# A change to a kernel

A Trainium2 kernel in Tile. Each change is traced through the code before it is run; then its result is given, and at the end why.

## The inputs

From the reference program:

~~~python
D_MODEL = 2048
BATCH = 1
SEQ = 256
DEPTH = 2
N_MIXERS = 2
N_META = 16
FNET_GROUPS = 8
SSD_EXPAND = 2
D_INNER = SSD_EXPAND * D_MODEL
SSD_HEAD_DIM = 64
SSD_HEADS = D_INNER // SSD_HEAD_DIM
SSD_GROUPS = 8
SSD_STATE = 128
CONV_WIDTH = 5
CHUNK = 256
GN = SSD_GROUPS * SSD_STATE
CONV_DIM = D_INNER + 2 * GN
D_IN_PROJ = D_INNER + CONV_DIM + 2 * SSD_HEADS
D_FF = (((8 * D_MODEL + 2) // 3 + 255) // 256) * 256
N_FNET = (DEPTH + 1) // 2
N_SSD = DEPTH // 2
EPS = 1e-6
kernel_name = "hybrid_fnet_ssd_meta_encoder"
_drawn_inputs = setup_inputs
def setup_inputs(seed: int = 0) -> dict:
    key = jax.random.key(seed)
    ks = jax.random.split(key, 18)
    f32 = jnp.float32
    nrm = lambda k, shape, s: jax.random.normal(k, shape, f32) * s
    dt0 = jnp.exp(jax.random.uniform(ks[9], (N_SSD, 2, SSD_HEADS), f32, math.log(1e-3), math.log(1e-1)))
    return {
        "x": nrm(ks[0], (BATCH, SEQ, D_MODEL), 1.0),
        "meta_tokens": nrm(ks[1], (N_META, D_MODEL), 1.0),
        "norm_mix_w": 1.0 + nrm(ks[2], (DEPTH, D_MODEL), 0.02),
        "norm_ffn_w": 1.0 + nrm(ks[3], (DEPTH, D_MODEL), 0.02),
        "norm_final_w": 1.0 + nrm(ks[4], (D_MODEL,), 0.02),
        "fnet_w_out": nrm(ks[5], (N_FNET, D_MODEL, D_MODEL), D_MODEL ** -0.5),
        "ssd_w_in": nrm(ks[6], (N_SSD, D_MODEL, D_IN_PROJ), D_MODEL ** -0.5),
        "ssd_conv_w": nrm(ks[7], (N_SSD, CONV_WIDTH, CONV_DIM), CONV_WIDTH ** -0.5),
        "ssd_conv_b": nrm(ks[8], (N_SSD, CONV_DIM), 0.01),
        "ssd_dt_bias": dt0 + jnp.log(-jnp.expm1(-dt0)),
        "ssd_a_log": jnp.log(jax.random.uniform(ks[10], (N_SSD, 2, SSD_HEADS), f32, 1.0, 16.0)),
        "ssd_d": 1.0 + nrm(ks[11], (N_SSD, SSD_HEADS), 0.02),
        "ssd_norm_w": 1.0 + nrm(ks[12], (N_SSD, D_INNER), 0.02),
        "ssd_w_out": nrm(ks[13], (N_SSD, D_INNER, D_MODEL), D_INNER ** -0.5),
        "ffn_w_gate": nrm(ks[14], (DEPTH, D_MODEL, D_FF), D_MODEL ** -0.5),
        "ffn_w_up": nrm(ks[15], (DEPTH, D_MODEL, D_FF), D_MODEL ** -0.5),
        "ffn_w_down": nrm(ks[16], (DEPTH, D_FF, D_MODEL), D_FF ** -0.5),
    }
def setup_inputs(seed=0):
    import zlib
    import numpy as np
    out = dict(_drawn_inputs(seed))
    spreads = {}
    factors = {'norm_ffn_w': 3.086,
     'norm_final_w': 2.862,
     'ssd_conv_b': 5.805,
     'ssd_d': 8.0,
     'ssd_norm_w': 4.537}
    for name, (base, spread) in spreads.items():
        noise = np.random.default_rng([zlib.crc32(name.encode()), seed]).standard_normal(out[name].shape)
        drawn = base * np.exp(spread * noise) if base else spread * noise
        out[name] = __import__('jax').numpy.asarray(drawn.astype(out[name].dtype))
    for name, factor in factors.items():
        out[name] = (out[name] * factor).astype(out[name].dtype)
    return out
~~~

## The kernel

This version passes the check below. Parts that the changes do not touch are left out, as marked.

~~~python
from contextlib import ExitStack
import numpy as np
import concourse.bacc as bacc
import concourse.bass as bass
import concourse.tile as tile
from concourse import mybir
from concourse._compat import with_exitstack
from concourse.bass_utils import run_bass_kernel_spmd
F32 = mybir.dt.float32
F32R = mybir.dt.float32r
I32 = mybir.dt.int32
AF = mybir.ActivationFunctionType
ALU = mybir.AluOpType
PSUM = bass.MemoryType.PSUM
DRAM = bass.MemoryType.DRAM
P = 128
D = 2048
NB = D // P
NM = 16
KM = 64 + NM
S = 256
L = NM + S
FG = 8
FD = D // FG
NK = L // 2 + 1
DI = 4096
HD = 64
H = 64
G = 8
HG = H // G
NST = 128
DFF = 5632
NF = DFF // P
EPS = 1e-6
CA = (NM, NM + P)
CB = (NM + P, L)
XC, BC, CC = 0, DI, DI + G * NST
NRAW, NSP = 3, 4
RUN = 1024
LINE = 128
LP = 320
HC = 8
NEG = -1.0e30
@with_exitstack
def encoder(ctx: ExitStack, tc: tile.TileContext, I, out):
    nc = tc.nc
    V, SC, GP, PE = nc.vector, nc.scalar, nc.gpsimd, nc.tensor
    const = ctx.enter_context(tc.tile_pool(name="const", bufs=1))
    wpool = ctx.enter_context(tc.tile_pool(name="wpool", bufs=1))
    npool = ctx.enter_context(tc.tile_pool(name="npool", bufs=1))
    pmm = ctx.enter_context(tc.tile_pool(name="pmm", bufs=4, space=PSUM))
    ptp = ctx.enter_context(tc.tile_pool(name="ptp", bufs=4, space=PSUM))
    dram = ctx.enter_context(tc.tile_pool(name="dram", bufs=1, space=DRAM))
    def mmtile():
        return pmm.tile([P, 512], F32, tag="mm", name="mm")
    def tptile():
        return ptp.tile([P, 512], F32, tag="tp", name="tp")
    const.tile([P, LINE - 32], F32, name="pad")
    hT = const.tile([P, NB, L], F32, name="hT")
    g2 = const.tile([P, 2 * NB * LP], F32R, name="g2")
# ... lines 61 to 63 left out
    ident = const.tile([P, P], F32, name="ident")
    ones = const.tile([P, P], F32, name="ones")
    cols = const.tile([P, 4 * P], F32, name="cols")
    def col(i):
        return cols[:, i : i + 1]
    def wmix(i, b):
        return col(i * NB + b)
    def wffn(i, b):
        return col(32 + i * NB + b)
    def weights(src, k0, nk, c0, ncol, place=16, first=None):
        w = wpool.tile([P, nk, ncol], F32, tag="w", name="w", bufs=NRAW)
        k1 = RUN // ncol
        nc.sync.dma_start(w.rearrange("p (u k) c -> p u (k c)", k=k1),
                          src[k0 // k1 : (k0 + nk) // k1, c0 // ncol].rearrange("u p x -> p u x"))
        parts = []
        n = min(nk, RUN // ncol)
        for k in range(0, nk, n):
            ks = slice(k, k + n)
            at, gap = (place if first is None or k else first), 0
            if place is None:
                at, gap = 16 * ((k0 + k) % 4), 16
            wh, wl = (wpool.tile([P, RUN + LINE // 2], F32R, tag=t, name=t, bufs=NSP)[:, at : at + n * (gap + ncol)]
                      .rearrange("p (k c) -> p k c", c=gap + ncol)[:, :, gap:] for t in ("wh", "wl"))
            with tc.high_priority(offset=70):
                SC.copy(wh, w[:, ks, :])
                V.tensor_tensor(out=wl, in0=w[:, ks, :], in1=wh.bitcast(F32), op=ALU.subtract)
            parts.append((wh, wl))
        return parts
    def mm3(ps, lhs, rhs, start, stop):
        PE.matmul(ps, lhs[0], rhs[0], start=start, stop=False)
        PE.matmul(ps, lhs[0], rhs[1], start=False, stop=False)
        PE.matmul(ps, lhs[1], rhs[0], start=False, stop=stop)
    def wsl(u, k, c0=0, n=P):
        each = u[0][0].shape[1]
        return tuple(x[:, k % each, c0 : c0 + n] for x in u[k // each])
    gh1, gl1 = (x.rearrange("p b t -> p (b t)")[:, : NB * S].rearrange("p (b t) -> p b t", t=S) for x in (gh, gl))
    def gsl(k, a, b=L, wide=False):
        if wide:
            return ghw[:, k, a:b], glw[:, k, a:b]
        if (a, b) == (NM, L):
            return gh1[:, k, :], gl1[:, k, :]
        return gh[:, k, a:b], gl[:, k, a:b]
    def gemm_in(src, c0, lo, wide=False, turn=False):
        n = L - lo
        place = 48 if n == S else 16 if wide or n < L else None
        pss = [mmtile(), mmtile()]
        for k0 in (0, 8):
            u = weights(src, k0, 8, c0, 256, place, 0 if turn and k0 == 0 else None)
            for k in range(8):
                for j in range(2):
                    mm3(pss[j][:, :n], wsl(u, k, j * P), gsl(k0 + k, lo, L, wide), k0 + k == 0, k0 + k == NB - 1)
        return pss
    def rsqrt(pool, x, n, tag):
        yi = pool.tile([P, n], I32, tag=tag + "i", name=tag + "i")
        t = pool.tile([P, n], F32, tag=tag + "t", name=tag + "t")
        y = pool.tile([P, n], F32, tag=tag + "y", name=tag + "y")
        V.tensor_scalar(out=yi, in0=x.bitcast(I32), scalar1=1, scalar2=None, op0=ALU.logical_shift_right)
        V.tensor_scalar(out=y.bitcast(I32), in0=yi, scalar1=-1.0, scalar2=float(0x5F3759DF),
                        op0=ALU.mult, op1=ALU.add)
        for it in range(3):
            V.tensor_tensor(out=t, in0=y, in1=y, op=ALU.mult)
            V.scalar_tensor_tensor(out=t, in0=t, scalar=-0.5, in1=x, op0=ALU.mult, op1=ALU.mult)
            V.scalar_tensor_tensor(out=y, in0=t, scalar=1.5, in1=y, op0=ALU.add, op1=ALU.mult)
        return y
    rbc = npool.tile([P, L], F32, name="rbc")
    ssq = npool.tile([P, L], F32, name="ssq")
    npool.tile([P, L], F32, tag="sq", name="sq", bufs=1)
    npool.tile([P, L], I32, tag="nyi", name="nyi")
    npool.tile([P, LINE // 2], F32, name="pad2")
    def norm_block(b, wcol, lo, wide=False):
        high, low = gsl(b, lo, L, wide)
        SC.activation(high, hT[:, b, lo:], AF.Identity, bias=0.0, scale=wcol)
        V.scalar_tensor_tensor(out=low, in0=hT[:, b, lo:], scalar=wcol,
                               in1=high.bitcast(F32), op0=ALU.mult, op1=ALU.subtract)
        if b == 0:
            SC.activation(ssq[:, lo:], hT[:, b, lo:], AF.Square)
        else:
            sq = npool.tile([P, L], F32, tag="sq", name="sq", bufs=1)
            SC.activation(sq[:, lo:], hT[:, b, lo:], AF.Square)
            GP.tensor_tensor(out=ssq[:, lo:], in0=ssq[:, lo:], in1=sq[:, lo:], op=ALU.add)
    def norm_scale(lo):
        ps = tptile()
        PE.matmul(ps[:, : L - lo], ones, ssq[:, lo:], start=True, stop=True)
        x = npool.tile([P, L], F32, tag="sq", name="nx", bufs=1)
        V.tensor_scalar(out=x[:, lo:], in0=ps[:, : L - lo], scalar1=1.0 / D, scalar2=EPS,
                        op0=ALU.mult, op1=ALU.add)
        yi = npool.tile([P, L], I32, tag="nyi", name="nyi")
        t = npool.tile([P, L], F32, tag="nyi", name="nt")
        y = rbc
        V.tensor_scalar(out=yi[:, lo:], in0=x[:, lo:].bitcast(I32), scalar1=1, scalar2=None,
                        op0=ALU.logical_shift_right)
        V.tensor_scalar(out=y[:, lo:].bitcast(I32), in0=yi[:, lo:], scalar1=-1.0, scalar2=float(0x5F3759DF),
                        op0=ALU.mult, op1=ALU.add)
# ... lines 157 to 162 left out
    with ExitStack() as fx:
        early = fx.enter_context(tc.tile_pool(name="early", bufs=1))
        x = early.tile([P, 2, D], F32, name="x")
        xm = early.tile([KM, D], F32, name="xm")
        feat = early.tile([P, 2, 2, FD], F32, name="feat")
        rows = early.tile([P, 4, P], F32, name="rows")
        xm3 = early.tile([KM, D], F32R, name="xm3")
        fth = early.tile([P, 2, 2, FD], F32R, name="fth")
        ftl = early.tile([P, 2, 2, FD], F32R, name="ftl")
        fh = early.tile([P, NB, L], F32R, name="fh")
        fl = early.tile([P, NB, L], F32R, name="fl")
        tok = (ssq, npool.tile([P, L], F32, tag="sq", name="tok1", bufs=1))
        tokM = rbc[:KM]
        tm3 = spare[:KM, :L]
        th = early.tile([P, 2, L], F32R, name="th")
        tl = early.tile([P, 2, L], F32R, name="tl")
        xh = fh.rearrange("p b t -> p (b t)")[:, : 2 * D].rearrange("p (c d) -> p c d", c=2)
        xl = fl.rearrange("p b t -> p (b t)")[:, : 2 * D].rearrange("p (c d) -> p c d", c=2)
        xin = I["x"][0]
        GP.memset(xm, 0.0)
        V.memset(ones, 1.0)
        SC.dma_start(ident, I["c_ident"])
        for q in range(4):
            nc.sync.dma_start(x[:, 0, q * 512 : (q + 1) * 512], xin[0:P, q * 512 : (q + 1) * 512])
        for i in range(3):
            nc.sync.dma_start(xm[32 * i : 32 * i + NM, :], I["meta_tokens"])
        for q in range(4):
            nc.sync.dma_start(x[:, 1, q * 512 : (q + 1) * 512], xin[P : 2 * P, q * 512 : (q + 1) * 512])
        nc.sync.dma_start(rows, I["vectors"].rearrange("(i r) p -> r i p", r=P))
        for c in range(2):
            nc.sync.dma_start(tok[c], I["c_tok"][:, c])
        nc.sync.dma_start(tokM, I["c_tokm"])
        nc.sync.dma_start(feat, I["c_feat"])
        def high(c, qs):
            SC.copy(xh[:, c, qs], x[:, c, qs])
            GP.tensor_tensor(out=xl[:, c, qs], in0=x[:, c, qs], in1=xh[:, c, qs].bitcast(F32), op=ALU.subtract)
        def highM(qs):
            SC.copy(xm3[:, qs], xm[:, qs])
            GP.tensor_tensor(out=xm3[64:KM, qs], in0=xm[64:KM, qs], in1=xm3[64:KM, qs].bitcast(F32), op=ALU.subtract)
        def transposes(c, q):
            ps = tptile()
            for j in range(4):
                b = 4 * q + j
                PE.transpose(ps[:, j * P : (j + 1) * P], x[:, c, b * P : (b + 1) * P], ident)
            return ps
        def residual(c, q, ps):
            lo = (CA, CB)[c][0]
            SC.copy(hT[:, 4 * q : 4 * q + 4, lo : lo + P], ps.rearrange("p (b t) -> p b t", t=P))
        quarters = [slice(q * 512, (q + 1) * 512) for q in range(4)]
        ms3 = early.tile([P, 3], F32, name="ms3")
        bst = early.tile([P, 2, 4, 6], F32, name="bst")
        mv = early.tile([P, 2, 2], F32, name="mv")
        ssm = early.tile([P, 1], F32, name="ssm")
        V.memset(ms3, 1.0)
        def mean_square(c):
            V.bn_aggr(out=mv[:, c, :], in_=bst[:, c])
            V.scalar_tensor_tensor(out=ms3[:, c : c + 1], in0=mv[:, c, 0:1], scalar=mv[:, c, 0:1],
                                   in1=mv[:, c, 1:2], op0=ALU.mult, op1=ALU.add)
        def table(c, r):
            SC.activation(th[:, c, :], tok[c], AF.Identity, bias=0.0, scale=r)
            V.scalar_tensor_tensor(out=tl[:, c, :], in0=tok[c], scalar=r, in1=th[:, c, :].bitcast(F32),
                                   op0=ALU.mult, op1=ALU.subtract)
        with tc.manual_schedule():
            pss = []
            for q, qs in enumerate(quarters):
                V.bn_stats(out=bst[:, 0, q, :], in_=x[:, 0, qs])
                pss.append(transposes(0, q))
                high(0, qs)
            mean_square(0)
            V.tensor_scalar(out=ms3[:, 0:1], in0=ms3[:, 0:1], scalar1=EPS, scalar2=None, op0=ALU.add)
            rA = rsqrt(early, ms3[:, 0:1], 1, "rA")
            residual(0, 0, pss[0])
            residual(0, 1, pss[1])
            SC.activation(gl.rearrange("p b t -> p (b t)")[:KM, :D], xm, AF.Square, accum_out=ssm[:KM])
            residual(0, 2, pss[2])
            residual(0, 3, pss[3])
            ps = mmtile()
            for b in range(NB):
                PE.transpose(ps[:, b * NM : (b + 1) * NM], xm[:NM, b * P : (b + 1) * P], ident[:NM, :NM])
            SC.copy(hT[:, :, 0:NM], ps[:, : NB * NM].rearrange("p (b t) -> p b t", t=NM))
            pss = []
            for q, qs in enumerate(quarters):
                V.bn_stats(out=bst[:, 1, q, :], in_=x[:, 1, qs])
                pss.append(transposes(1, q))
            high(1, quarters[0])
            residual(1, 0, pss[0])
            residual(1, 1, pss[1])
            ps = mmtile()
            for i in range(4):
                PE.transpose(ps[:, i * P : (i + 1) * P], rows[:, i, :], ident)
            mean_square(1)
            V.tensor_scalar(out=ms3[:KM, 2:3], in0=ssm[:KM], scalar1=1.0 / D, scalar2=None, op0=ALU.mult)
            V.tensor_scalar(out=ms3[:, 1:3], in0=ms3[:, 1:3], scalar1=EPS, scalar2=None, op0=ALU.add)
            table(0, rA)
            rB = rsqrt(early, ms3[:, 1:3], 2, "rB")
            highM(quarters[0])
            SC.copy(cols, ps)
            residual(1, 2, pss[2])
            residual(1, 3, pss[3])
            table(1, rB[:, 0:1])
            SC.activation(tm3, tokM, AF.Identity, bias=0.0, scale=rB[:KM, 1:2])
            V.scalar_tensor_tensor(out=tm3[32 : 32 + NM, :], in0=tokM[32 : 32 + NM, :],
                                   scalar=rB[32 : 32 + NM, 1:2], in1=tm3[32 : 32 + NM, :].bitcast(F32),
                                   op0=ALU.mult, op1=ALU.subtract)
            high(1, quarters[1])
            highM(quarters[1])
            for b0, nb in ((0, 8), (8, 4), (12, 4)):
                bl = range(b0, b0 + nb)
                pss = [mmtile() if b % 2 else tptile() for b in bl]
                for c in range(2):
                    for b, ps in zip(bl, pss):
                        bs = slice(b * P, (b + 1) * P)
                        mm3(ps[:, :L], (xh[:, c, bs], xl[:, c, bs]), (th[:, c, :], tl[:, c, :]), c == 0, False)
                        if c == 1:
                            PE.matmul(ps[:, :L], xm3[:, bs], tm3, start=False, stop=True)
                for b, ps in zip(bl, pss):
                    if b in (0, 4):
                        high(1, quarters[b // 4 + 2])
                        highM(quarters[b // 4 + 2])
                    if b == 8:
                        SC.copy(fth, feat)
                        V.tensor_tensor(out=ftl, in0=feat, in1=fth.bitcast(F32), op=ALU.subtract)
                    SC.activation(gh[:, b, :], ps[:, :L], AF.Identity, bias=0.0, scale=wmix(0, b))
                    V.scalar_tensor_tensor(out=gl[:, b, :], in0=ps[:, :L], scalar=wmix(0, b),
                                           in1=gh[:, b, :].bitcast(F32), op0=ALU.mult, op1=ALU.subtract)
        vh4 = gh.rearrange("p (u b) k -> p u b k", b=2)
        vl4 = gl.rearrange("p (u b) k -> p u b k", b=2)
        fh4 = fh.rearrange("p (u b) t -> p u b t", b=2)
        fl4 = fl.rearrange("p (u b) t -> p u b t", b=2)
        for g0, ng in ((0, 3), (3, 3), (6, 2)):
            gs = slice(g0, g0 + ng)
            for j in range(2):
                js = slice(j * P, (j + 1) * P)
                pa, pb = mmtile(), mmtile()
                for i, (pi, ks) in enumerate(((pa, slice(0, NK + 1)), (pb, slice(NK - 1, L)))):
                    for kb in range(2):
                        mm3(pi[:, : ng * (ks.stop - ks.start)], (fth[:, i, kb, js], ftl[:, i, kb, js]),
                            (vh4[:, gs, kb, ks], vl4[:, gs, kb, ks]), kb == 0, kb == 1)
                room = x[:, j, :]
                sb = room[:, : ng * (NK - 2)].rearrange("p (u k) -> p u k", k=NK - 2)
                f = room[:, 512 : 512 + ng * L].rearrange("p (u t) -> p u t", t=L)
                pav = pa[:, : ng * (NK + 1)].rearrange("p (u k) -> p u k", k=NK + 1)
                SC.copy(sb, pb[:, : ng * (NK - 1)].rearrange("p (u k) -> p u k", k=NK - 1)[:, :, 1:])
                SC.copy(f[:, :, 0 : NK : NK - 1], pav[:, :, 0 : NK : NK - 1])
                V.tensor_tensor(out=f[:, :, 1 : NK - 1], in0=pav[:, :, 1 : NK - 1], in1=sb, op=ALU.subtract)
                V.tensor_tensor(out=f[:, :, L - 1 : NK - 1 : -1], in0=pav[:, :, 1 : NK - 1], in1=sb, op=ALU.add)
                SC.copy(fh4[:, gs, j, :], f)
                V.tensor_tensor(out=fl4[:, gs, j, :], in0=f, in1=fh4[:, gs, j, :].bitcast(F32), op=ALU.subtract)
        for mp in range(NB // 2):
            pss = [mmtile(), mmtile()]
            for k0 in (0, 8):
                u = weights(I["fnet_w_out"], k0, 8, mp * 256, 256, None)
                for k in range(8):
                    for j in range(2):
                        mm3(pss[j][:, :L], wsl(u, k, j * P), (fh[:, k0 + k, :], fl[:, k0 + k, :]),
                            k0 + k == 0, k0 + k == NB - 1)
            for j in range(2):
                m = 2 * mp + j
                V.tensor_tensor(out=hT[:, m, :], in0=pss[j][:, :L], in1=hT[:, m, :], op=ALU.add)
                norm_block(m, wffn(0, m), 0, True)
    def swiglu(layer, lo, tmp, pieces, down):
        n = L - lo
        wg, wu = I["ffn_w_gate"][layer], I["ffn_w_up"][layer]
        pending, f0 = None, 0
        for nf in pieces:
            hh = tmp.tile([P, HC, n + -n % 64], F32R, tag="hh", name="hh", bufs=2)[:, :, :n]
            hl = tmp.tile([P, HC, n + -n % 64], F32R, tag="hl", name="hl", bufs=2)[:, :, :n]
            for fp in range(nf // 2):
                c0 = (f0 + 2 * fp) * P
                s2 = []
                gate = gemm_in(wg, c0, lo, lo == 0, lo > 0 and fp == 0)
                if c0 == 0:
                    norm_scale(lo)
                for ps in gate:
                    t1 = tmp.tile([P, n], F32, tag="t1", name="t1", bufs=2)
                    V.tensor_tensor(out=t1, in0=ps[:, :n], in1=rbc[:, lo:], op=ALU.mult)
                    s1 = tmp.tile([P, n], F32, tag="s1", name="s1", bufs=3)
                    SC.activation(s1, t1, AF.Silu)
                    GP.tensor_tensor(out=s1, in0=s1, in1=rbc[:, lo:], op=ALU.mult)
                    s2.append(s1)
                for j, ps in enumerate(gemm_in(wu, c0, lo, lo == 0, lo > 0 and c0 == 0)):
                    f = 2 * fp + j
                    t2 = tmp.tile([P, n], F32, tag="t2", name="t2", bufs=2)
                    V.tensor_tensor(out=t2, in0=ps[:, :n], in1=s2[j], op=ALU.mult)
                    SC.copy(hh[:, f, :], t2)
                    GP.tensor_tensor(out=hl[:, f, :], in0=t2, in1=hh[:, f, :].bitcast(F32), op=ALU.subtract)
            if pending is not None:
                down(*pending)
            pending = (f0, nf, hh, hl)
            f0 += nf
        down(*pending)
    with ExitStack() as fx:
        tmp = fx.enter_context(tc.tile_pool(name="ffn0", bufs=1))
        def down0(f0, nf, hh, hl):
            for mp in range(NB // 2):
                pss = [mmtile(), mmtile()]
                u = weights(I["w_down0"], f0, nf, mp * 256, 256)
                for k in range(nf):
                    for j in range(2):
                        mm3(pss[j][:, :L], wsl(u, k, j * P), (hh[:, k, :], hl[:, k, :]), k == 0, k == nf - 1)
                for j in range(2):
                    m = 2 * mp + j
                    V.tensor_tensor(out=hT[:, m, :], in0=pss[j][:, :L], in1=hT[:, m, :], op=ALU.add)
                    if f0 + nf == NF:
                        norm_block(m, wmix(1, m), 0)
        swiglu(0, 0, tmp, (4, 8, 8, 8, 8, 8), down0)
    with ExitStack() as fx:
        sc0 = fx.enter_context(tc.tile_pool(name="ssdc", bufs=1))
        w_out = I["ssd_w_out"]
        tm = sc0.tile([P, 5, P], F32, name="tm")
        tmM = sc0.tile([NM, H], F32, name="tmM")
        decA = sc0.tile([P, H], F32, name="decA")
        dsk = sc0.tile([P, H], F32, name="dsk")
        rtok = sc0.tile([P, 2 + 2 * 8], F32, name="rtok")[:, 0:2]
        scr = dram.tile([P, 2 * P], F32, name="scr")
        GP.dma_start(dsk, I["ssd_d"][0].partition_broadcast(P))
        sp = fx.enter_context(tc.tile_pool(name="ssd", bufs=1))
        so = fx.enter_context(tc.tile_pool(name="ssdo", bufs=1))
        def heads(ap, n=P):
            return ap.unsqueeze(2).broadcast_to([n, HG, HD])
        def byhead(ap):
            return ap.rearrange("p (e d) -> p e d", d=HD)
        def pbtile():
            return sp.tile([P, HG * P], F32, tag="pb", name="pb", bufs=4)
        sched = {}
        clock = [0]
        def later(n, fn):
            sched.setdefault(clock[0] + n, []).append(fn)
        def slot_done():
            for fn in sched.pop(clock[0], []):
                fn()
            clock[0] += 1
        def step_sizes():
            u = weights(I["w_dt"], 0, NB, 0, P)
            ps = mmtile()
            for k in range(NB):
                mm3(ps[:, :L], wsl(u, k), gsl(k, 0), k == 0, k == NB - 1)
            norm_scale(0)
            pr = tptile()
            PE.matmul(pr[:, 0:1], ssq[:, CA[0] : CA[1]], ones[:, 0:1], start=True, stop=True)
            PE.matmul(pr[:, 1:2], ssq[:, CB[0] : CB[1]], ones[:, 0:1], start=True, stop=True)
            mst = sc0.tile([P, 2], F32, name="mst")
            V.tensor_scalar(out=mst, in0=pr[:, 0:2], scalar1=1.0 / D, scalar2=EPS, op0=ALU.mult, op1=ALU.add)
# ... lines 406 to 411 left out
            acol = sc0.tile([P, 1], F32, name="acol")
            SC.activation(acol, col(65), AF.Exp)
            V.scalar_tensor_tensor(out=t, in0=v, scalar=-1.0, in1=v, op0=ALU.mult, op1=ALU.max)
            SC.activation(t, t, AF.Exp, scale=-1.0)
            V.tensor_scalar(out=q, in0=t, scalar1=2.0, scalar2=None, op0=ALU.add)
            V.reciprocal(q, q)
# ... lines 418 to 427 left out
            SC.activation(ld, dt, AF.Ln)
            for a, b in ((0, NM), CA, CB):
                V.tensor_tensor_scan(out=incl[:, a:b], data0=ones[:, : b - a], data1=dA[:, a:b], initial=0.0,
                                     op0=ALU.mult, op1=ALU.add)
# ... lines 432 to 466 left out
        def conv(ps, blk, lo, dst):
            n = L - lo
            u = so.tile([P, L], F32, tag="cu", name="cu", bufs=2)
            V.tensor_tensor(out=u[:, :n], in0=ps[:, :n], in1=rbc[:, lo:], op=ALU.mult)
            a = so.tile([P, L], F32, tag="ca", name="ca", bufs=2)
            def w(j):
                return col(114 + j * 48 + blk)
            SC.activation(a[:, :n], u[:, :n], AF.Identity, bias=col(66 + blk), scale=w(2))
            for j, (o0, o1, i0) in ((0, (2, n, 0)), (1, (1, n, 0)), (3, (0, n - 1, 1)), (4, (0, n - 2, 2))):
                V.scalar_tensor_tensor(out=a[:, o0:o1], in0=u[:, i0 : i0 + o1 - o0], scalar=w(j),
                                       in1=a[:, o0:o1], op0=ALU.mult, op1=ALU.add)
            SC.activation(dst, a[:, :n], AF.Silu)
        def to_tokens(src, dst, dstM):
            ps = tptile()
            PE.transpose(ps[:, 0:P], src[:, CA[0] : CA[1]], ident)
            PE.transpose(ps[:, P : 2 * P], src[:, CB[0] : CB[1]], ident)
            PE.transpose(ps[:NM, 2 * P : 3 * P], src[:, 0:NM], ident)
            SC.copy(dst, ps[:, : 2 * P].rearrange("p (c d) -> p c d", d=P))
            SC.copy(dstM, ps[:NM, 2 * P : 3 * P])
        def out_group(gi, q, yh, yl):
            u = weights(w_out, gi * 4, 4, q * 512, 512, 48, None if q % 2 else 0)
            for jp in range(2):
                pss = [mmtile(), mmtile()]
                for k in range(4):
                    for j in range(2):
                        mm3(pss[j][:, :S], wsl(u, k, (2 * jp + j) * P), (yh[k], yl[k]), k == 0, k == 3)
                for j, ps in enumerate(pss):
                    m = 4 * q + 2 * jp + j
                    V.tensor_tensor(out=hT[:, m, NM:], in0=ps[:, :S], in1=hT[:, m, NM:], op=ALU.add)
                    if gi == G - 1:
                        norm_block(m, wffn(1, m), NM)
        def group_rest(gi, cT, btok, btokM, xt, xtM, zs, cb):
# ... lines 499 to 502 left out
            def kernels(c):
                for d in range(2):
                    pb = pbs[gi, c, d]
                    o, sgn = ((fo, 1.0), (bo, -1.0))[d]
                    for e in range(HG):
                        SC.activation(pb[:, e, :], pb[:, e, :], AF.Exp, bias=tm[:, c, o + e : o + e + 1], scale=sgn)
                k = pbs[gi, c, 0]
                V.tensor_tensor(out=k, in0=k, in1=pbs[gi, c, 1], op=ALU.add)
                V.tensor_tensor(out=k, in0=k, in1=cb[:, c, :].unsqueeze(1).broadcast_to([P, HG, P]),
                                op=ALU.mult)
                kern[c] = k
            xw = sp.tile([P, 2, 512], F32, tag="xw", name="xw", bufs=1)
            xwM = xtM
            st = sp.tile([P, 3, 512], F32, tag="st", name="st", bufs=1)
            def weigh():
                GP.tensor_tensor(out=byhead(xw[:, 0, :]), in0=byhead(xt[:, 0, :]),
                                 in1=heads(tm[:, 2, fo : fo + HG]), op=ALU.mult)
                GP.tensor_tensor(out=byhead(xw[:, 1, :]), in0=byhead(xt[:, 1, :]),
                                 in1=heads(tm[:, 3, bo : bo + HG]), op=ALU.mult)
                GP.tensor_tensor(out=byhead(xwM), in0=byhead(xtM), in1=heads(tmM[:, fo : fo + HG], NM), op=ALU.mult)
            def states():
                ps = tptile()
                PE.matmul(ps, btM, xwM, start=True, stop=True)
                SC.copy(st[:, 0, :], ps)
                ps = tptile()
                PE.matmul(ps, bt[:, 0, :], xw[:, 0, :], start=True, stop=True)
                GP.tensor_tensor(out=byhead(st[:, 1, :]), in0=byhead(st[:, 0, :]),
                                 in1=heads(decA[:, fo : fo + HG]), op=ALU.mult)
                V.tensor_tensor(out=st[:, 1, :], in0=ps, in1=st[:, 1, :], op=ALU.add)
                ps = tptile()
                PE.matmul(ps, bt[:, 1, :], xw[:, 1, :], start=True, stop=True)
                SC.copy(st[:, 2, :], ps)
            sums = so.tile([P, 2], F32, tag="sums", name="sums", bufs=2)
            gated = []
            def mix(c):
                if c == 0:
                    gated.append(sp.tile([P, 2, 512], F32, tag="yg", name="yg", bufs=1))
# ... lines 540 to 543 left out
                V.tensor_tensor(out=byhead(yc), in0=byhead(po),
                                in1=heads(tm[:, 4 if c == 0 else 3, fo : fo + HG]), op=ALU.mult)
                xd = sp.tile([P, 512], F32, tag="xd", name="xd", bufs=1)
                GP.tensor_tensor(out=byhead(xd), in0=byhead(xt[:, c, :]),
                                 in1=heads(dsk[:, fo : fo + HG]), op=ALU.mult)
                if c == 0:
                    po = tptile()
                    PE.matmul(po, ct[:, cs], st[:, 2, :], start=True, stop=True)
                    yb = sp.tile([P, 512], F32, tag="yb", name="yb", bufs=1)
                    V.tensor_tensor(out=byhead(yb), in0=byhead(po),
                                    in1=heads(tm[:, 2, bo : bo + HG]), op=ALU.mult)
                    GP.tensor_tensor(out=xd, in0=xd, in1=yb, op=ALU.add)
                V.tensor_tensor(out=yc, in0=yc, in1=xd, op=ALU.add)
                py = tptile()
                for e in range(HG):
                    PE.matmul(py[:, e * HD : (e + 1) * HD], kern[c][:, e, :],
                              xt[:, c, e * HD : (e + 1) * HD], start=True, stop=True)
                V.tensor_tensor(out=yc, in0=py, in1=yc, op=ALU.add)
                V.tensor_tensor(out=yc, in0=yc, in1=zs[:, c, :], op=ALU.mult)
                sqj = sp.tile([P, 512], F32, tag="yb", name="sqj", bufs=1)
                SC.activation(sqj, yc, AF.Square, accum_out=sums[:, c : c + 1])
            if gj == 0:
                yl2 = sp.tile([P, 2, S], F32R, tag="yl2", name="yl2", bufs=1)
                room = [spare[:, j * S : (j + 1) * S] for j in range(6)] + [yl2[:, j, :] for j in range(2)]
            else:
                y8 = sp.tile([P, 8, S], F32R, tag="y8", name="y8", bufs=1)
                room = [y8[:, j, :] for j in range(8)]
            yh, yl = room[:4], room[4:]
            def norm():
                V.tensor_scalar(out=sums, in0=sums, scalar1=1.0 / 512, scalar2=EPS, op0=ALU.mult, op1=ALU.add)
                rg = rsqrt(so, sums, 2, "rg")
                later(1, lambda: back(rg))
            def back(rg):
                dg = sp.tile([P, 2, P], F32, tag="dg", name="dg", bufs=1)
                V.tensor_tensor(out=dg, in0=ident.unsqueeze(1).broadcast_to([P, 2, P]),
                                in1=rg.unsqueeze(2).broadcast_to([P, 2, P]), op=ALU.mult)
                for c in range(2):
                    ps = tptile()
                    for j in range(4):
                        PE.matmul(ps[:, j * P : (j + 1) * P], gated[0][:, c, j * P : (j + 1) * P], dg[:, c, :],
                                  start=True, stop=True)
                    for j in range(4):
                        pj, wj = ps[:, j * P : (j + 1) * P], col(354 + 4 * gi + j)
                        yhj = yh[j][:, c * P : (c + 1) * P]
                        SC.activation(yhj, pj, AF.Identity, bias=0.0, scale=wj)
                        V.scalar_tensor_tensor(out=yl[j][:, c * P : (c + 1) * P], in0=pj, scalar=wj,
                                               in1=yhj.bitcast(F32), op0=ALU.mult, op1=ALU.subtract)
            drop(gi)
            weigh()
# ... lines 593 to 601 left out
        def decays(gi):
            for c in range(2):
                for d in range(2):
                    pb = pbtile().rearrange("p (e l) -> p e l", l=P)
                    GP.dma_start(pb, scr[d * H + gi * HG : d * H + (gi + 1) * HG, c * P : (c + 1) * P]
                                 .partition_broadcast(P))
                    pbs[gi, c, d] = pb
        def drop(gi):
            for c in range(2):
                for d in range(2):
                    pb = pbs[gi, c, d]
                    sgn = 1 if d == 0 else -1
                    GP.affine_select(out=pb, in_=pb, pattern=[[0, HG], [sgn, P]], compare_op=ALU.is_ge,
                                     fill=sgn * NEG, base=0, channel_multiplier=-sgn)
        step_sizes()
# ... lines 617 to 619 left out
        for gi in range(G):
            if gi % 2 == 0:
                bT = so.tile([P, 2, L], F32, tag="bT", name="bT", bufs=2)
                cT = so.tile([P, 2, S + 2], F32, tag="cT", name="cT", bufs=1)
                btok = sp.tile([P, 2, 2, P], F32, tag="btok", name="btok", bufs=2)
                btokM = sp.tile([NM, 2, P], F32, tag="btokM", name="btokM", bufs=2)
                for j, ps in enumerate(gemm_in(I["w_xbc"], BC + gi * P, 0)):
                    conv(ps, 32 + gi + j, 0, bT[:, j, :])
                    later(1, lambda j=j, bT=bT, btok=btok, btokM=btokM:
                          to_tokens(bT[:, j, :], btok[:, j], btokM[:, j, :]))
                slot_done()
                for j, ps in enumerate(gemm_in(I["w_xbc"], CC + gi * P, NM - 2)):
                    conv(ps, 40 + gi + j, NM - 2, cT[:, j, :])
                slot_done()
            xt = sp.tile([P, 2, 512], F32, tag="xt", name="xt", bufs=2)
            xtM = sp.tile([NM, 512], F32, tag="xtM", name="xtM", bufs=1)
            cb = sp.tile([P, 2, P], F32, tag="cb", name="cb", bufs=1)
            def source_target(gj=gi % 2, cb=cb, bT=bT, cT=cT):
                ps = tptile()
                for c, (a, b) in enumerate((CA, CB)):
                    PE.matmul(ps[:, c * P : (c + 1) * P], bT[:, gj, a:b], cT[:, gj, 2 + c * P : 2 + (c + 1) * P],
                              start=True, stop=True)
                SC.copy(cb, ps[:, : 2 * P].rearrange("p (c l) -> p c l", l=P))
            later(1, source_target)
            for h2 in range(2):
                for j, ps in enumerate(gemm_in(I["w_xbc"], XC + gi * 512 + h2 * 256, 0)):
                    bj = 2 * h2 + j
                    xs = so.tile([P, L], F32, tag="xs", name="xs", bufs=4)
# ... lines 648 to 651 left out
            zs = sp.tile([P, 2, 512], F32, tag="zs", name="zs", bufs=1)
            pz = [mmtile(), mmtile()]
            for k in range(NB):
                if k % 4 == 0:
                    u = weights(I["w_z"], k, 4, gi * 512, 512, None)
                for c, (a, b) in enumerate((CA, CB)):
                    mm3(pz[c], gsl(k, a, b), wsl(u, k % 4, 0, 512), k == 0, k == NB - 1)
            for c in range(2):
                SC.activation(zs[:, c, :], pz[c], AF.Silu, scale=rtok[:, c : c + 1])
            rest = (gi, cT, btok, btokM, xt, xtM, zs, cb)
            later(0, lambda rest=rest: outs.__setitem__(rest[0], group_rest(*rest)))
            slot_done()
            for go in (gi - 2, gi - 1) if gi == G - 1 else (gi - 2,):
                if go >= 0:
                    for h2 in range(2):
                        for q in (2 * h2, 2 * h2 + 1):
                            out_group(go, q, *outs[go])
                            if go == G - 2 and h2 == 1:
                                slot_done()
                        if not (go == G - 2 and h2 == 1):
                            slot_done()
        while sched:
            slot_done()
        for q in range(4):
            out_group(G - 1, q, *outs[G - 1])
    with ExitStack() as fx:
        tmp = fx.enter_context(tc.tile_pool(name="ffn1", bufs=1))
        htok = tmp.tile([P, 2, D], F32, name="htok")
        fw = tmp.tile([P, D], F32, name="fw")
        GP.dma_start(fw, I["norm_final_w"].partition_broadcast(P))
        sqj = tmp.tile([P, 512], F32, name="fsq")
        small = tmp.tile([P, LINE], F32, name="fsmall")
        sums = small[:, 0:8].rearrange("p (c q) -> p c q", c=2)
        ms = small[:, 8:10]
        def down1(f0, nf, hh, hl):
            if f0 == 0:
                for q in range(4):
                    for c, (a, b) in enumerate((CA, CB)):
                        ps = tptile()
                        for j in range(4):
                            PE.transpose(ps[:, j * P : (j + 1) * P], hT[:, 4 * q + j, a:b], ident)
                        SC.copy(htok[:, c, q * 512 : (q + 1) * 512], ps)
            last = f0 + nf == NF
            def add(c, q, pd):
                hc = htok[:, c, q * 512 : (q + 1) * 512]
                V.tensor_tensor(out=hc, in0=pd, in1=hc, op=ALU.add)
                if last:
                    SC.activation(sqj, hc, AF.Square, accum_out=sums[:, c, q : q + 1])
                    if c == 0:
                        V.tensor_tensor(out=hc, in0=hc, in1=fw[:, q * 512 : (q + 1) * 512], op=ALU.mult)
            def product(c, q, us, pd, ks):
                ts = slice(c * P, (c + 1) * P)
                for k in ks:
                    mm3(pd, (hh[:, k, ts], hl[:, k, ts]), wsl(us[k // 4], k % 4, 0, 512), k == 0, k == nf - 1)
            def units(q):
                return [weights(I["w_down1"], f0 + k0, min(4, nf), q * 512, 512, 0) for k0 in range(0, nf, 4)]
            if not last:
                for q in range(4):
                    us = units(q)
                    pds = [mmtile(), mmtile()]
                    for k in range(nf):
                        for c in range(2):
                            product(c, q, us, pds[c], (k,))
                    for c in range(2):
                        add(c, q, pds[c])
                return
            us = [units(q) for q in range(4)]
            for c in range(2):
                for q in range(4):
                    pd = mmtile()
                    product(c, q, us[q], pd, range(nf))
                    add(c, q, pd)
                final_norm(c)
        def final_norm(c):
            mc = ms[:, c : c + 1]
            V.tensor_reduce(out=mc, in_=sums[:, c, :], op=ALU.add, axis=mybir.AxisListType.X)
            V.tensor_scalar(out=mc, in0=mc, scalar1=1.0 / D, scalar2=EPS, op0=ALU.mult, op1=ALU.add)
            rf = rsqrt(tmp, mc, 1, f"rf{c}")
            for q in range(4):
                qs = slice(q * 512, (q + 1) * 512)
                hc = htok[:, c, qs]
                if c == 1:
                    V.scalar_tensor_tensor(out=hc, in0=hc, scalar=rf, in1=fw[:, qs], op0=ALU.mult, op1=ALU.mult)
                else:
                    SC.activation(hc, hc, AF.Identity, bias=0.0, scale=rf)
                nc.sync.dma_start(out[0, c * P : (c + 1) * P, qs], hc)
        swiglu(1, NM, tmp, (8, 8, 8, 8, 8, 2, 2), down1)
def tables():
    t = np.arange(L)[:, None]
    k = np.arange(NK)[None, :]
    th = 2 * np.pi * ((t * k) % L) / L
    s = 1.0 / np.sqrt(L * FD)
    tk = np.concatenate([np.cos(th), np.sin(th[:, 1 : NK - 1])], 1) * s
    tok = tk[NM:].reshape(2, P, L).transpose(1, 0, 2)
    tokm = np.zeros((KM, L))
    for i in range(3):
        tokm[32 * i : 32 * i + NM] = tk[:NM]
    d = np.arange(FD)
    ph = 2 * np.pi * ((d[:, None] * d[None, :]) % FD) / FD
    feat = np.stack([np.cos(ph), np.sin(ph)], 0).reshape(2, 2, P, FD).transpose(2, 0, 1, 3)
    c = {"c_ident": np.eye(P), "c_tok": tok, "c_tokm": tokm, "c_feat": feat}
    return {n: np.ascontiguousarray(a, dtype=np.float32) for n, a in c.items()}
_PLAIN = ["x", "meta_tokens", "norm_final_w", "ssd_d"]
_VECTORS = ["norm_mix_w", "norm_ffn_w", "ssd_dt_bias", "ssd_a_log", "ssd_conv_b", "ssd_conv_w", "ssd_norm_w"]
def blocks(w, ncol):
    k = RUN // ncol
    m = w.reshape(*w.shape[:-2], w.shape[-2] // (k * P), k, P, w.shape[-1] // ncol, ncol)
    m = np.moveaxis(m, (-2, -3, -4), (-4, -3, -2))
    return np.ascontiguousarray(m).reshape(*m.shape[:-2], RUN)
# ... lines 761 to 777 left out
def kernel(**inputs):
    arrays = arrays_of(inputs)
    nc = bacc.Bacc("TRN2", target_bir_lowering=False, num_devices=1)
    I = {n: nc.dram_tensor(n, a.shape, mybir.dt.from_np(a.dtype), kind="ExternalInput").ap()
         for n, a in arrays.items()}
    out = nc.dram_tensor("out", (1, S, D), F32, kind="ExternalOutput").ap()
    with tile.TileContext(nc) as tc:
        encoder(tc, I, out)
    r = run_bass_kernel_spmd(nc, [arrays], core_ids=[0])
    return r.results[0]["out"]
~~~

## The check

Each version is built for the chip and then run in the instruction-level simulator with its race detector on. The run must end, and the outputs must be finite and agree with the reference within bounds. A version can fail by a data race, a semaphore race, a deadlock, NaN or inf, wrong values, a read of memory that it has not written, or a refusal by the build. The simulator fills memory that was never written with NaN and refuses most reads of bytes that still belong to an earlier tile. Tile gives a tile its slot at its first write; tiles of one tag take their slots in the order in which the code first writes them, while other ready work may be reordered; a deadlock over slots is found when the kernel is built.

## Change 1, to the kernel above

~~~diff
--- before.py
+++ after.py
@@ -231,50 +231,50 @@
             mean_square(0)
             V.tensor_scalar(out=ms3[:, 0:1], in0=ms3[:, 0:1], scalar1=EPS, scalar2=None, op0=ALU.add)
             rA = rsqrt(early, ms3[:, 0:1], 1, "rA")
-            residual(0, 0, pss[0])
-            residual(0, 1, pss[1])
+            for q in range(3):
+                residual(0, q, pss[q])
             SC.activation(gl.rearrange("p b t -> p (b t)")[:KM, :D], xm, AF.Square, accum_out=ssm[:KM])
-            residual(0, 2, pss[2])
+            psm = mmtile()
+            for b in range(NB):
+                PE.transpose(psm[:, b * NM : (b + 1) * NM], xm[:NM, b * P : (b + 1) * P], ident[:NM, :NM])
+            V.bn_stats(out=bst[:, 1, 0, :], in_=x[:, 1, quarters[0]])
+            table(0, rA)
+            high(1, quarters[0])
             residual(0, 3, pss[3])
-            ps = mmtile()
-            for b in range(NB):
-                PE.transpose(ps[:, b * NM : (b + 1) * NM], xm[:NM, b * P : (b + 1) * P], ident[:NM, :NM])
-            SC.copy(hT[:, :, 0:NM], ps[:, : NB * NM].rearrange("p (b t) -> p b t", t=NM))
-            pss = []
-            for q, qs in enumerate(quarters):
-                V.bn_stats(out=bst[:, 1, q, :], in_=x[:, 1, qs])
-                pss.append(transposes(1, q))
-            high(1, quarters[0])
-            residual(1, 0, pss[0])
-            residual(1, 1, pss[1])
-            ps = mmtile()
-            for i in range(4):
-                PE.transpose(ps[:, i * P : (i + 1) * P], rows[:, i, :], ident)
+            SC.copy(hT[:, :, 0:NM], psm[:, : NB * NM].rearrange("p (b t) -> p b t", t=NM))
+            highM(quarters[0])
+            for q in range(1, 4):
+                V.bn_stats(out=bst[:, 1, q, :], in_=x[:, 1, quarters[q]])
             mean_square(1)
             V.tensor_scalar(out=ms3[:KM, 2:3], in0=ssm[:KM], scalar1=1.0 / D, scalar2=None, op0=ALU.mult)
             V.tensor_scalar(out=ms3[:, 1:3], in0=ms3[:, 1:3], scalar1=EPS, scalar2=None, op0=ALU.add)
-            table(0, rA)
             rB = rsqrt(early, ms3[:, 1:3], 2, "rB")
-            highM(quarters[0])
-            SC.copy(cols, ps)
-            residual(1, 2, pss[2])
-            residual(1, 3, pss[3])
-            table(1, rB[:, 0:1])
-            SC.activation(tm3, tokM, AF.Identity, bias=0.0, scale=rB[:KM, 1:2])
-            V.scalar_tensor_tensor(out=tm3[32 : 32 + NM, :], in0=tokM[32 : 32 + NM, :],
-                                   scalar=rB[32 : 32 + NM, 1:2], in1=tm3[32 : 32 + NM, :].bitcast(F32),
-                                   op0=ALU.mult, op1=ALU.subtract)
-            high(1, quarters[1])
-            highM(quarters[1])
             for b0, nb in ((0, 8), (8, 4), (12, 4)):
                 bl = range(b0, b0 + nb)
-                pss = [mmtile() if b % 2 else tptile() for b in bl]
+                pss = []
                 for c in range(2):
-                    for b, ps in zip(bl, pss):
+                    for b in bl:
                         bs = slice(b * P, (b + 1) * P)
+                        if c == 0:
+                            if b == 4 and b0 == 0:
+                                psr = tptile()
+                                for i in range(4):
+                                    PE.transpose(psr[:, i * P : (i + 1) * P], rows[:, i, :], ident)
+                                SC.copy(cols, psr)
+                                high(1, quarters[1])
+                                highM(quarters[1])
+                            pss.append(mmtile() if b - b0 < nb // 2 else tptile())
+                        ps = pss[b - b0]
                         mm3(ps[:, :L], (xh[:, c, bs], xl[:, c, bs]), (th[:, c, :], tl[:, c, :]), c == 0, False)
                         if c == 1:
                             PE.matmul(ps[:, :L], xm3[:, bs], tm3, start=False, stop=True)
+                    if (b0, c) == (0, 0):
+                        table(1, rB[:, 0:1])
+                        SC.activation(tm3, tokM, AF.Identity, bias=0.0, scale=rB[:KM, 1:2])
+                        V.scalar_tensor_tensor(out=tm3[32 : 32 + NM, :], in0=tokM[32 : 32 + NM, :],
+                                               scalar=rB[32 : 32 + NM, 1:2],
+                                               in1=tm3[32 : 32 + NM, :].bitcast(F32),
+                                               op0=ALU.mult, op1=ALU.subtract)
                 for b, ps in zip(bl, pss):
                     if b in (0, 4):
                         high(1, quarters[b // 4 + 2])
@@ -285,6 +285,9 @@
                     SC.activation(gh[:, b, :], ps[:, :L], AF.Identity, bias=0.0, scale=wmix(0, b))
                     V.scalar_tensor_tensor(out=gl[:, b, :], in0=ps[:, :L], scalar=wmix(0, b),
                                            in1=gh[:, b, :].bitcast(F32), op0=ALU.mult, op1=ALU.subtract)
+                if b0:
+                    for q in (b0 // 4 * 2 - 4, b0 // 4 * 2 - 3):
+                        residual(1, q, transposes(1, q))
         vh4 = gh.rearrange("p (u b) k -> p u b k", b=2)
         vl4 = gl.rearrange("p (u b) k -> p u b k", b=2)
         fh4 = fh.rearrange("p (u b) t -> p u b t", b=2)
@@ -681,8 +684,9 @@
         GP.dma_start(fw, I["norm_final_w"].partition_broadcast(P))
         sqj = tmp.tile([P, 512], F32, name="fsq")
         small = tmp.tile([P, LINE], F32, name="fsmall")
-        sums = small[:, 0:8].rearrange("p (c q) -> p c q", c=2)
-        ms = small[:, 8:10]
+        sums = small[:, 0:10].rearrange("p (c q) -> p c q", c=2)
+        ms = small[:, 10:12]
+        V.memset(sums[:, 0, 4:5], 0.0)
         def down1(f0, nf, hh, hl):
             if f0 == 0:
                 for q in range(4):
@@ -692,17 +696,20 @@
                             PE.transpose(ps[:, j * P : (j + 1) * P], hT[:, 4 * q + j, a:b], ident)
                         SC.copy(htok[:, c, q * 512 : (q + 1) * 512], ps)
             last = f0 + nf == NF
-            def add(c, q, pd):
-                hc = htok[:, c, q * 512 : (q + 1) * 512]
-                V.tensor_tensor(out=hc, in0=pd, in1=hc, op=ALU.add)
+            def add(c, q, pd, n0=0, n=512):
+                hc = htok[:, c, q * 512 + n0 : q * 512 + n0 + n]
+                V.tensor_tensor(out=hc, in0=pd[:, :n], in1=hc, op=ALU.add)
                 if last:
-                    SC.activation(sqj, hc, AF.Square, accum_out=sums[:, c, q : q + 1])
+                    i = q + (n0 > 0)
+                    SC.activation(sqj[:, :n], hc, AF.Square, accum_out=sums[:, c, i : i + 1])
                     if c == 0:
                         V.tensor_tensor(out=hc, in0=hc, in1=fw[:, q * 512 : (q + 1) * 512], op=ALU.mult)
-            def product(c, q, us, pd, ks):
+                    elif q < 2:
+                        GP.tensor_tensor(out=hc, in0=hc, in1=fw[:, q * 512 : (q + 1) * 512], op=ALU.mult)
+            def product(c, q, us, pd, ks, n0=0, n=512):
                 ts = slice(c * P, (c + 1) * P)
                 for k in ks:
-                    mm3(pd, (hh[:, k, ts], hl[:, k, ts]), wsl(us[k // 4], k % 4, 0, 512), k == 0, k == nf - 1)
+                    mm3(pd[:, :n], (hh[:, k, ts], hl[:, k, ts]), wsl(us[k // 4], k % 4, n0, n), k == 0, k == nf - 1)
             def units(q):
                 return [weights(I["w_down1"], f0 + k0, min(4, nf), q * 512, 512, 0) for k0 in range(0, nf, 4)]
             if not last:
@@ -718,23 +725,24 @@
             us = [units(q) for q in range(4)]
             for c in range(2):
                 for q in range(4):
-                    pd = mmtile()
-                    product(c, q, us[q], pd, range(nf))
-                    add(c, q, pd)
+                    for n0, n in ((0, 256), (256, 256)) if (c, q) == (1, 3) else ((0, 512),):
+                        pd = mmtile()
+                        product(c, q, us[q], pd, range(nf), n0, n)
+                        add(c, q, pd, n0, n)
                 final_norm(c)
         def final_norm(c):
             mc = ms[:, c : c + 1]
             V.tensor_reduce(out=mc, in_=sums[:, c, :], op=ALU.add, axis=mybir.AxisListType.X)
             V.tensor_scalar(out=mc, in0=mc, scalar1=1.0 / D, scalar2=EPS, op0=ALU.mult, op1=ALU.add)
             rf = rsqrt(tmp, mc, 1, f"rf{c}")
-            for q in range(4):
+            for q in (0, 2, 1, 3):
                 qs = slice(q * 512, (q + 1) * 512)
                 hc = htok[:, c, qs]
-                if c == 1:
+                if c == 1 and q >= 2:
                     V.scalar_tensor_tensor(out=hc, in0=hc, scalar=rf, in1=fw[:, qs], op0=ALU.mult, op1=ALU.mult)
                 else:
                     SC.activation(hc, hc, AF.Identity, bias=0.0, scale=rf)
-                nc.sync.dma_start(out[0, c * P : (c + 1) * P, qs], hc)
+                (SC if (c, q) == (1, 1) else nc.sync).dma_start(out[0, c * P : (c + 1) * P, qs], hc)
         swiglu(1, NM, tmp, (8, 8, 8, 8, 8, 2, 2), down1)
 def tables():
     t = np.arange(L)[:, None]
~~~

### Trace

1. Hunks in the diff's order.
 - Token-stage prologue: `residual(0, q)` for q 0 to 2 in a loop; `psm` (tag "mm") replaces `ps` for the meta transposes; `table(0, rA)`, `high(1, quarters[0])` and `highM(quarters[0])` move up; the `transposes(1, q)` calls leave.
 - Product loop: PSUM tiles are made lazily, first half of each group "mm", second half "tp"; `psr` (tag "tp") is made at b = 4 and feeds `cols`; `high(1, quarters[1])` and its `highM` sit there; `table(1, ...)` and `tm3` come after the c = 0 pass.
 - After evacuation with `b0` nonzero: two `residual(1, q, transposes(1, q))`.
 - Final layer: `sums` becomes 2 x 5 in `small[:, 0:10]`, `ms` becomes `small[:, 10:12]`, plus a memset of one column.
 - `add` and `product` take `n0, n`; the last (c, q) = (1, 3) is split into two 256-wide halves; a GpSimd multiply by `fw` is added for c = 1, q < 2.
 - `final_norm`: order 0, 2, 1, 3, different engine by q, and one output DMA issued from `SC`.

2. Slots of tag "tp", four deep, inside `manual_schedule`, where a slot wait on a later instruction can deadlock. First writes in order: T(0,0) to T(0,3) are 1 to 4; `psr` is 5; b = 4, 5, 6, 7 are 6 to 9.
 Tile 5 needs tile 1 free: `residual(0, 0)` is earlier. Tiles 6 and 7 need the residuals for q 1 and 2, and tile 8 needs `residual(0, 3, pss[3])`; all are earlier. Tile 9 (b = 7) takes `psr`'s slot, whose only reader `SC.copy(cols, psr)` is written at b = 4, before b = 7.
 Group (8, 4): b = 10, 11 are tiles 10, 11 and need b = 4, 5, evacuated earlier. T(1,0) and T(1,1) are 12 and 13 and need b = 6, 7, evacuated. b = 14, 15 need b = 10, 11; T(1,2) and T(1,3) need T(1,0) and T(1,1), each consumed by its own `residual`. Every release precedes its waiter in the text.

3. Slots of tag "mm": `psm` is 1, b = 0 to 3 are 2 to 5, b = 8, 9 are 6, 7, b = 12, 13 are 8, 9. Tile 5 (b = 3) needs `psm` read by `SC.copy(hT[:, :, 0:NM], psm...)`, which precedes the product loop. Tiles 6 to 9 need b = 0 to 3, evacuated in the first group. In the first group eight accumulation groups are open in eight distinct banks, so no `start` clears another group's bits.

4. Can the engine queues wait on each other in a cycle? ACT now runs `table(0, rA)` before `residual(0, 3)`; it needs `rA` (VectorE, earlier) and `tok[0]` (a load at the top). VectorE's part of `table(0)` follows ACT's `th`. PE for c = 0, b = 0 to 3 needs only `th/tl[:, 0]` and `xh/xl[:, 0]`.
 ACT's `SC.copy(cols, psr)` waits on PE's row transposes, placed after those four products, which need nothing later from ACT. `table(1, ...)` needs `rB`, which VectorE reaches after `bn_stats` and `mean_square(1)`; the PE work behind which they wait, `transposes(0, q)` through ACT's `residual(0, q)` for q 0 to 2, is earlier. No cycle.

5. Is each operand of the c = 1 pass written in time? For b 0 to 7 it reads `xh[:, 1, 0:1024]` and `xm3[:, 0:1024]`: quarter 0 from the prologue, quarter 1 at b = 4 of the c = 0 pass. `th/tl[:, 1]` and `tm3` are written by the block under `(b0, c) == (0, 0)`, textually between the passes. b = 8 to 11 need quarter 2, written at `if b in (0, 4)` with b = 0; b = 12 to 15 need quarter 3, written at b = 4. `wmix(0, b)` reads `cols` in the evacuation, after its copy. All columns have a writer.

6. Statistics: `bst[:, 1, 0]` is written before `table(0)`, and `for q in range(1, 4)` writes the other three before `mean_square(1)`. `ms3[:, 2:3]` on partitions 80 to 127 keeps the memset 1.0. `ssm` is the ACT accumulator output, earlier. `rA` and `rB` have separate tags, so no scale is overwritten.

7. Moved residuals: for b0 = 8, `8 // 4 * 2 - 4` = 0 and -3 gives 1; for b0 = 12, 2 and 3. Each quarter of hT's CB columns is written exactly once. Does anything overwrite `x[:, 1, :]` first? `room = x[:, j, :]` comes after the whole section, and Tile orders that write behind the transposes' reads. First reader of hT is the `fnet_w_out` accumulate. `psm` as 16 x 16 = 256 columns and `psr` as 512 both fit one bank.

8. `sums`: with c = 2 and q = 5, c = 0 uses columns 0 to 3 plus column 4. That last column has no accumulator writer, since for c = 0 n0 is always 0; `V.memset(sums[:, 0, 4:5], 0.0)` fills it. For c = 1, q = 3: n0 = 0 gives i = 3 and n0 = 256 gives i = 3 + 1 = 4. So five columns are written before `tensor_reduce`, and `ms` at 10:12 does not overlap 0:10. `small` has 128 columns. The early memset takes space that ssd pools held; Tile makes it wait on their accessors, all earlier.

9. Split product: the last piece has nf = 2, so `units(q)` yields one `weights` of nk = 2 with a single `wh/wl` part; each = 2. `wsl(us[0], k, 256, 256)` gives columns 256:512 and `pd[:, :256]` matches. Four q hold all four "wh"/"wl" slots to the end, and no further `weights` follows. `htok` slices are q*512 + n0, 256 wide; the halves cover 1536:2048. The non-last path uses defaults with n = 512. Each half takes a new "mm" tile whose predecessor's reader, `add`, is already written.

10. Is `fw` applied once everywhere? c = 0: in `add`, all q, full width. c = 1: q 0, 1 on GpSimd in `add`, then ACT scales only; q 2, 3 through `scalar_tensor_tensor` with `fw`. The square reads `hc` before the GpSimd multiply in program order, so Tile's write-after-read dependency protects the sum. GpSimd's operands are all SBUF; the Trainium skill's PSUM page bars it only from PSUM.

11. Output: the four q in order 0, 2, 1, 3 cover every slice, eight disjoint regions of `out`. `SC.dma_start` for (1, 1) is a plain copy without cast; the Trainium skill's DMA page lists ACT as an issuer of hardware-generated DMAs. ACT writes `hc` just before, and issue order alone would not prove completion, so Tile's tracked dependency supplies the wait.

12. Left-out lines (`norm_scale`'s tail, the views of `g2`) are untouched here. The riskiest access is b = 7 taking `psr`'s bank in manual order, closed by `SC.copy(cols, psr)` at b = 4; the next is `sums[:, 0, 4]`, closed by the memset. No fault was found; the forecast is that the version passes.

Verdict before the run: it passes the check (chance of passing: 88 in 100).

### Result

The version passed the check. It also gave the right result on a Trainium2 chip.

## Why change 1 passed

A near version deadlocked:

~~~text
DeadlockException: Deadlock detected!
Tile tp_252 (needed by I-253, InstMatmult from kernel.py::262) is waiting for a slot of tag 'tp' (without tag= or offset=, a tile's tag is its name) of pool 'ptp' (bufs=4); all of that tag's slots are held by tp_224, tp_232, tp_240, tp_248.
Tile wh_685 (needed by I-687, InstTensorCopy from kernel.py::88) is waiting for a slot of tag 'wh' (without tag= or offset=, a tile's tag is its name) of pool 'wpool' (bufs=4); all of that tag's slots are held by wh_557, wh_561, wh_615, wh_619.
[cut]
~~~

From that version to this one:

~~~diff
--- before.py
+++ after.py
@@ -257,5 +257,5 @@
                         bs = slice(b * P, (b + 1) * P)
                         if c == 0:
-                            if b == 7:
+                            if b == 4 and b0 == 0:
                                 psr = tptile()
                                 for i in range(4):
@@ -264,5 +264,5 @@
                                 high(1, quarters[1])
                                 highM(quarters[1])
-                            pss.append(mmtile() if b % 2 else tptile())
+                            pss.append(mmtile() if b - b0 < nb // 2 else tptile())
                         ps = pss[b - b0]
                         mm3(ps[:, :L], (xh[:, c, bs], xl[:, c, bs]), (th[:, c, :], tl[:, c, :]), c == 0, False)
~~~

The tight spot is tag "tp", four slots, inside `manual_schedule`. During the first c = 0 pass it must serve `psr` and four product tiles, and product tiles are released only by the evacuation after the c = 1 pass. So `psr` must not be the fifth, and it must be copied before the fifth is written.

Here `if b == 4 and b0 == 0` comes before any product takes "tp", because `b - b0 < nb // 2` gives b = 0 to 3 to "mm". By count, the four slots that the `residual(0, q)` calls released serve `psr` and b = 4, 5, 6; the fifth tile, b = 7, has a slot because `SC.copy(cols, psr)` released `psr`'s.

The near version gave even b to "tp" and made `psr` at b = 7. Then b = 0, 2, 4, 6 hold all four slots, tp_224, tp_232, tp_240, tp_248, and `psr` is tp_252: by the hunk's line numbers `kernel.py::262` is the row transpose into `psr`. Their evacuation comes later and also reads `wmix(0, b)` from `cols`, which needs `psr`: a cycle. The wait of wh_685 is likely downstream, the products that read earlier weights being stuck.

By the same count either hunk alone would already keep `psr` from being fifth: at b = 4 with alternating tags it is third, and at b = 7 with the new tags it is fourth, each time copied before the fifth tile, which can take any free slot. Neither was run. The rule comes from the code's order and the message.

The trace in hindsight. The forecast was right. Step 2 decided it: its recount holds, with `psr` fifth on "tp", b = 4 to 7 sixth to ninth, and `psr` copied before b = 7.

Step 4 is false in "needs only `th/tl[:, 0]` and `xh/xl[:, 0]`": b = 3 also needs `psm`'s slot, released by the ACT copy that step 3 names. Step 6 is false in "keeps the memset 1.0": the next add makes it 1.0 plus `EPS`.

Step 12 rests on the left-out views of `g2` and tail of `norm_scale` being untouched. The passed check settles the slot waits, at the build, and the five `sums` columns, in simulation; the separate chip run gave the right result.

To carry over. When a scratch tile is moved into a loop with a fixed schedule whose tiles of the same tag stay open until a later pass, count first writes against `bufs`, and check that a slot is free at the scratch tile's own first write and that its reader comes before the write that needs its slot.
